# A change to a kernel

A Trainium2 kernel in raw Bass for eight cores. Each change is traced through the code before it is run; then its result is given, and at the end why.

## The inputs

From the reference program:

~~~python
D_MODEL = 1024
BATCH = 1
SEQ = 1024
DEPTH = 1
CHUNK = 64
WINDOW = 128
WIN_CHUNKS = WINDOW // CHUNK
HEAD_DIM = 64
N_Q_HEADS = 8
N_KV_HEADS = 2
Q_PER_KV = N_Q_HEADS // N_KV_HEADS
ATTN_WIDTH = N_Q_HEADS * HEAD_DIM
KV_WIDTH = N_KV_HEADS * HEAD_DIM
ROPE_THETA = 10000.0
CONV_WIDTH = D_MODEL // 2
CONV_K = 3
D_FF = 2816
FFN_RES = 0.5
ALPHA = (2.0 * DEPTH) ** 0.25
BETA = (8.0 * DEPTH) ** -0.25
LN_EPS = 1e-5
N_COND = 9
MAX_OFFSET = 1 << 14
SPLIT_Q = ATTN_WIDTH
SPLIT_K = SPLIT_Q + KV_WIDTH
SPLIT_V = SPLIT_K + KV_WIDTH
SPLIT_CB = SPLIT_V + CONV_WIDTH
SPLIT_CC = SPLIT_CB + CONV_WIDTH
SPLIT_CX = SPLIT_CC + CONV_WIDTH
SPLIT_GA = SPLIT_CX + D_MODEL
IN_WIDTH = SPLIT_GA + D_MODEL
kernel_name = "hybrid_swa_shortconv_macaron_encoder"
~~~

The reference program's inputs, by name, type and shape, before any split over the cores:

~~~text
x: float32 [1, 1024, 1024]
c: float32 [1, 1024]
positions: int32 [1, 1024]
w_cond: float32 [1, 1024, 9216]
b_cond: float32 [1, 9216]
ffn1_w1: float32 [1, 1024, 2816]
ffn1_w3: float32 [1, 1024, 2816]
ffn1_w2: float32 [1, 2816, 1024]
ln1_g: float32 [1, 1024]
ln1_b: float32 [1, 1024]
w_in: float32 [1, 1024, 4352]
attn_sinks: float32 [1, 8]
conv_w: float32 [1, 3, 512]
w_branch_attn: float32 [1, 512, 1024]
w_branch_conv: float32 [1, 512, 1024]
w_out: float32 [1, 1024, 1024]
ln2_g: float32 [1, 1024]
ln2_b: float32 [1, 1024]
ffn2_w1: float32 [1, 1024, 2816]
ffn2_w3: float32 [1, 1024, 2816]
ffn2_w2: float32 [1, 2816, 1024]
ln3_g: float32 [1, 1024]
ln3_b: float32 [1, 1024]
~~~

## The kernel

This version passes the check below. Parts that the changes do not touch are left out, as marked.

~~~python
from contextlib import ExitStack
import concourse.bass as bass
from concourse import mybir
import numpy as np
F32 = mybir.dt.float32
F32R = mybir.dt.float32r
I32 = mybir.dt.int32
ALU = mybir.AluOpType
ACT = mybir.ActivationFunctionType
AX = mybir.AxisListType
P = 128
CORES = 8
D = 1024
# ... lines 14 to 16 left out
HALO = CHUNK
KEYS = HALO + TOK
BAND = 2 * CHUNK
KD = D // P
D_FF = 2816
# ... lines 22 to 24 left out
GROUP = Q_HEADS // KV_HEADS
# ... lines 26 to 29 left out
N_COND = 9
ALPHA = 2.0 ** 0.25
FFN_RES = 0.5
# ... lines 33 to 37 left out
UNIT = 2048
NB = 512
RAW_SLOTS = 9
WARM_UP = 3
SPLIT_SLOTS = 4
AHEAD = 2
FF_CHUNKS = [NB] * (D_FF // NB) + [D_FF % NB]
N_CHUNKS = len(FF_CHUNKS)
TOGETHER = [2, 1]
def ffn_units(first, together):
    gate, up, down, at = [], [], [], first
# ... lines 49 to 68 left out
MIX_PARTS = [("q", 2), ("gate_b", 2), ("kv", 1), ("gate_c", 2), ("conv_x", 2), ("ma0", 2),
             ("ma1", 2), ("mc0", 2), ("mc1", 2), ("a0", 1), ("c0", 1), ("a1", 1), ("c1", 1),
             ("out", 4)]
MIX = {}
for name_, n_ in MIX_PARTS:
    MIX[name_] = list(range(at_, at_ + n_))
    at_ += n_
MIX_END = at_
# ... lines 77 to 83 stand in the diff
def cond_blocks(c):
    if c < KD:
        return [(1, c), (0, c)]
    v, m = divmod(c - KD, KD // 2)
    return [(2 + v, 2 * m), (2 + v, 2 * m + 1)]
N_START = 4 * TOGETHER[0]
START = [("cond", 0), ("cond", 1), ("weight", 0), ("weight", 1), ("cond", 2), ("cond", 3),
         ("weight", 2), ("weight", 3), ("cond", 4), ("cond", 5), ("weight", 4), ("weight", 5),
         ("cond", 6), ("weight", 6), ("weight", 7), ("cond", 7)]
def stream_order():
    order, c = list(START), KD
    after = {}
    with_ffn = 14
    for i in range(with_ffn):
        after[N_START + 2 + i * (FFN1_UNITS - N_START - 2) // with_ffn] = 1
# ... lines 99 to 106 stand in the diff
            order.append(("cond", c))
            c += 1
    assert c == N_COND_UNITS
    return order
STREAM = stream_order()
PLACE = {u: s for s, u in enumerate(STREAM)}
N_ROWS = 6
ROWS_AFTER = {-1: [0, 1], 0: [2, 3], 2: [4], 3: [5]}
T_BCOND = 0
# ... lines 116 to 122 left out
T_EYE = T_MASK + 1
T_ALL = T_EYE + P
TWO_PI = 2.0 * np.pi
CW1 = 6.28125
CW2 = float(np.floor((TWO_PI - CW1) * 2.0 ** 19) / 2.0 ** 19)
CW3 = float(np.float32(TWO_PI - CW1 - CW2))
ROUND = float(1.5 * 2.0 ** 23)
# ... lines 130 to 135 stand in the diff
SCORE_BANK = [4, 6]
ROW_BANK = [0, 2, 4, 6, 0, 2]
FIRST_TILES = [[(k, 0, part) for k in range(4) for part in range(2)]
               + [(k, 1, part) for part in range(2) for k in range(4)]
# ... lines 140 to 144 left out
GROW_BANK = [0, 5, 0]
def encoder_block(nc, stream, c_row, x_t, x_main, x_halo, table, pos, out):
    with ExitStack() as ctx:
        def sem(name):
            return ctx.enter_context(nc.semaphore(name))
        at = [nc.sbuf_base + (-nc.sbuf_base) % 32]
        def place(name, shape, dt=F32, offset=None):
            size = 4 * int(np.prod(shape[1:]))
            size += (-size) % 32
            if offset is None:
                offset = at[0]
                at[0] += size
            t = nc.alloc_sbuf_tensor_at(name, shape, dt, offset=offset)
            return t, offset + size
        raw, _ = place("raw", [P, RAW_SLOTS, UNIT])
        w_hi, _ = place("w_hi", [P, SPLIT_SLOTS, UNIT], F32R)
        w_lo, _ = place("w_lo", [P, RAW_SLOTS, UNIT], F32R, nc.sbuf_base + (-nc.sbuf_base) % 32)
        h_a, _ = place("h_a", [P, KD, 2 * P], F32R)
        h_b, _ = place("h_b", [P, KD, P], F32R)
        h_full, _ = place("h_full", [P, KD, KEYS])
        silu_c, _ = place("silu_c", [P, D])
        xm, _ = place("xm", [P, D])
        pre, _ = place("pre", [P, D])
        ln_rows, _ = place("ln_rows", [P, N_ROWS, D])
        grow, _ = place("grow", [P, D])
        tab, _ = place("tab", [P, T_ALL])
        pos_i, _ = place("pos_i", [P, 2], I32)
        pos_f, _ = place("pos_f", [P, 2])
        mod, _ = place("mod", [P, N_COND, KD])
        base, _ = place("base", [P, 2, KD])
        coef0, _ = place("coef0", [P, 2, KD])
# ... lines 176 to 182 stand in the diff
        ang, _ = place("ang", [P, 2, ROPE_HALF])
        turn, _ = place("turn", [P, 2, ROPE_HALF])
        turns, _ = place("turns", [P, 2, ROPE_HALF])
        cos_t, _ = place("cos_t", [P, 2, ROPE_HALF])
        sin_t, _ = place("sin_t", [P, 2, ROPE_HALF])
        nsin_t, _ = place("nsin_t", [P, 2, ROPE_HALF])
        soft, _ = place("soft", [P, 6, Q_HEADS])
        warm, _ = place("warm", [P, 1])
        shared = at[0]
        g_a, o = place("g_a", [P, 2, NB // P, 2 * P], F32R, shared)
# ... lines 193 to 199 left out
        ffn_end = o
        hi_start, _ = place("hi_start", [P, SPLIT_SLOTS, UNIT], F32R, ffn_end)
# ... lines 202 to 232 left out
        pre_h, o = place("pre_h", [HALO, D], F32, o)
        y_s, o = place("y_s", [HALO, D], F32, o)
        end = o
        prob, o = place("prob", [P, Q_HEADS, BAND], F32, late)
        prob_t, o = place("prob_t", [P, Q_HEADS, P], F32, o)
        mg_t, o = place("mg_t", [P, NB], F32, o)
        end = max(end, o)
        sig_c, _ = place("sig_c", [P, D], F32, t2_at)
# ... lines 241 to 247 stand in the diff
            i = SPLIT_NO[w]
            if SPLIT_SLOTS <= i < N_START:
                return hi_start[:, i - SPLIT_SLOTS, :]
            return w_hi[:, i % SPLIT_SLOTS, :]
        eye = tab[:, T_EYE:T_EYE + P]
        eye_h = tab[0:HALO, T_EYE:T_EYE + HALO]
        has_halo = tab[:, T_HASHALO:T_HASHALO + 1]
# ... lines 255 to 260 stand in the diff
        silu_c_done = sem("silu_c_done")
        rows_mm, rows_read = sem("rows_mm"), sem("rows_read")
        coef_done, h_made, h_hi, h_ready = sem("coef_done"), sem("h_made"), sem("h_hi"), sem("h_ready")
        silu_done, gate_moved, gate_sum, silu_h_done, up_moved = (
            sem("silu_done"), sem("gate_moved"), sem("gate_sum"), sem("silu_h_done"), sem("up_moved"))
        g_done, gh_done, g_turned, g_hi, g_ready = (sem("g_done"), sem("gh_done"), sem("g_turned"),
                                                    sem("g_hi"), sem("g_ready"))
        gate_made, grow_mm, grow_ready = sem("gate_made"), sem("grow_mm"), sem("grow_ready")
        y_half, y_moved, var_done, std_done, xn_done, xn_turned = (
            sem("y_half"), sem("y_moved"), sem("var_done"), sem("std_done"), sem("xn_done"),
            sem("xn_turned"))
        varh_done, stdh_done, xnh_done, xnh_turned = (sem("varh_done"), sem("stdh_done"),
                                                      sem("xnh_done"), sem("xnh_turned"))
        hh_made, hh_ready = sem("hh_made"), sem("hh_ready")
        angles_done, trig_done = sem("angles_done"), sem("trig_done")
        q_roped, k_roped, kh_roped, v_read, kv_moved, v_halo = (
            sem("q_roped"), sem("k_roped"), sem("kh_roped"), sem("v_read"), sem("kv_moved"),
            sem("v_halo"))
        qk_turned, qk_read, scores_mm, max_done, exp_done, sums_done, prob_done = (
            sem("qk_turned"), sem("qk_read"), sem("scores_mm"), sem("max_done"),
            sem("exp_done"), sem("sums_done"), sem("prob_done"))
        prob_turned, probt_read, av_mm, at_hi, at_ready = (
            sem("prob_turned"), sem("probt_read"), sem("av_mm"), sem("at_hi"), sem("at_ready"))
        gc_read, gc_moved, cx_moved, u_done, uh_done, gb_read = (
            sem("gc_read"), sem("gc_moved"), sem("cx_moved"), sem("u_done"), sem("uh_done"),
            sem("gb_read"))
        u_turned, ut_read, tap_done, conv_done, cv_hi, cv_ready = (
            sem("u_turned"), sem("ut_read"), sem("tap_done"), sem("conv_done"), sem("cv_hi"),
            sem("cv_ready"))
        sig_done, mg_done, mg_turned, mg_hi, mg_ready = (
            sem("sig_done"), sem("mg_done"), sem("mg_turned"), sem("mg_hi"), sem("mg_ready"))
        y_ready = sem("y_ready")
        dve_step = sem("dve_step")
# ... lines 294 to 310 stand in the diff
                if s == len(START):
                    sp.dma_start(pos_i[:, :], pos).then_inc(pos_in, 16)
                    sp.dma_start(xm[:, :], x_main).then_inc(xm_in, 16)
# ... lines 314 to 319 stand in the diff
                sp.dma_start(out[:, cols], xm[:, cols]).then_inc(stored, 16)
            sp.wait_ge(stored, 32)
        @block.tensor
        def _(pe):
            def products(dst, a, b, hi, lo, first, last):
                pe.matmul(dst, a, hi, start=first, stop=False)
                pe.matmul(dst, b, hi, start=False, stop=False)
                return pe.matmul(dst, a, lo, start=False, stop=last)
# ... lines 328 to 330 left out
            def split_parts(w, cols):
                return (hi_tile(w)[:, cols],
                        w_lo[:, PLACE[("weight", w)] % RAW_SLOTS, cols])
            def plain_tile(w, kk, bank, k):
                s = PLACE[("weight", w)]
                slot = s % RAW_SLOTS
                if kk == 0:
                    pe.wait_ge(raw_in[slot], 16 * (s // RAW_SLOTS + 1))
                mm = pe.matmul(ps[:, bank, :], h_full[:, k, 0:P],
                               raw[:, slot, kk * NB:(kk + 1) * NB], start=(k == 0),
                               stop=(k == KD - 1))
                if kk == UNIT // NB - 1:
                    mm.then_inc(unit_mm, 1)
            def unit_tile(units, i, kk, bank, width, a, b, halo):
# ... lines 345 to 348 left out
                first, last = k == 0, k == len(units) * depth - 1
                hi, lo = split_parts(w, slice(kk * width, (kk + 1) * width))
                mm = products(ps[:, bank, 0:width], a[:, k, 0:P], b[:, k, :], hi, lo, first, last)
                if halo is not None:
                    mm = halo_products(ps[:, halo, 0:width], a[:, k, P:2 * P], hi, lo, first, last)
                if kk == depth - 1:
                    mm.then_inc(unit_mm, 1)
# ... lines 356 to 375 left out
            def turn_g(f, j):
                pe.wait_ge(g_done, f * N_CHUNKS + j + 1)
                if f == 0:
                    pe.wait_ge(gh_done, j + 1)
                for t in range(FF_CHUNKS[j] // P):
                    cols = slice(t * P, (t + 1) * P)
                    mm = pe.transpose(ps[:, TURN_BANK[f][j], cols], g[:, cols], eye)
                if f == 0:
                    for t in range(FF_CHUNKS[j] // P):
                        mm = pe.transpose(ps[:, TURN_BANK[f][j] + 1, t * HALO:(t + 1) * HALO],
                                          g_h[:, t * P:(t + 1) * P], eye_h)
                mm.then_inc(g_turned, 1)
            def down_unit(f, j, i, own=True, halo=True):
                w = FFN[f][2][j][i]
# ... lines 390 to 402 stand in the diff
                                               hi, lo, first, last)
                    if final and own:
# ... lines 405 to 421 stand in the diff
                                      col[:, k:k + 1].broadcast_to([P, P]), eye)
                return mm
# ... lines 424 to 429 stand in the diff
                def halo(bank):
                    return bank + 1 if f == 0 else None
                for k, j, part in FIRST_TILES[f]:
                    i, kk = divmod(k, UNIT // NB)
                    units, bank = ((gate[j], GATE_BANK[f][j]), (up[j], UP_BANK[f][j]))[part]
                    ready(k)
                    if units[i] in PLAIN:
                        plain_tile(units[i], kk, bank, k)
                    else:
                        unit_tile(units, i, kk, bank, NB, h_a, h_b, halo(bank))
                for j in range(first, N_CHUNKS):
                    last = j - 1 if j > first else 0
                    pe.wait_ge(silu_done, done + last + 1)
                    if f == 0:
                        pe.wait_ge(gate_sum, last + 1)
                        if j == GATE_ROW_CHUNK[f] + 1:
                            pe.wait_ge(grow_ready, 1)
                    bank = GATE_BANK[f][j]
                    project(gate[j], bank, FF_CHUNKS[j], halo=halo(bank),
                            between=(lambda: turn_g(f, 0)) if j == first else None)
                    if j == first == 2:
                        turn_g(f, 1)
                    pe.wait_ge(g_done, done + last + 1)
                    if f == 0:
                        pe.wait_ge(g_ready, last + 1)
                    bank = UP_BANK[f][j]
                    project(up[j], bank, FF_CHUNKS[j], halo=halo(bank))
                    if j == GATE_ROW_CHUNK[f]:
# ... lines 458 to 464 stand in the diff
                        for i in range(0 if j == first else j - 1, j):
                            down_unit(f, i, 0)
                            down_unit(f, i, 1)
                        turn_g(f, j)
# ... lines 469 to 478 stand in the diff
                    down_unit(f, last, 0, own=False)
            def turn_norm(i):
                pe.wait_ge(xn_done, i + 1)
                for k in range(KD):
                    mm = pe.transpose(ps[:, k // 4, (k % 4) * P:(k % 4 + 1) * P],
                                      pre[:, k * P:(k + 1) * P], eye)
                    if k % 4 == 3:
                        mm.then_inc(xn_turned, 1)
            def ln_row(r):
                row(ROW_BANK[r], tab[:, T_LN + r * KD:T_LN + (r + 1) * KD]).then_inc(rows_mm, 1)
# ... lines 489 to 495 left out
            pe.wait_ge(raw_in[PLACE[("weight", 0)]], 16)
# ... lines 497 to 501 left out
            project_plain(MIX["q"], 3, ready=lambda k: pe.wait_ge(h_made, KD + k + 1))
            pe.wait_ge(xnh_done, 1)
            for k in range(KD):
                mm = pe.transpose(ps[:, 2, k * HALO:(k + 1) * HALO], pre_h[:, k * P:(k + 1) * P],
                                  eye_h)
            mm.then_inc(xnh_turned, 1)
# ... lines 508 to 525 left out
            for j in range(GROUP):
                for grp in range(KV_HEADS):
                    dims = slice(grp * HEAD_DIM, (grp + 1) * HEAD_DIM)
                    for n in range(TOK // CHUNK):
                        tokens, band = (slice(n * CHUNK, n * CHUNK + CHUNK),
                                        slice(n * CHUNK, n * CHUNK + BAND))
                        mm = pe.matmul(ps[tokens, SCORE_BANK[grp], j * BAND:(j + 1) * BAND],
                                       q_t[dims, j, tokens], k_t[dims, band], start=True, stop=True)
            mm.then_inc(scores_mm, 1)
# ... lines 535 to 543 left out
            for i in range(CONV_TILES):
                mm = pe.transpose(ps[:, 2, i * P:(i + 1) * P], gate_b[:, i * P:(i + 1) * P], eye)
            mm.then_inc(u_turned, 1)
# ... lines 547 to 549 left out
            for h in range(Q_HEADS):
                mm = pe.transpose(ps[:, 5 + h // GROUP, (h % GROUP) * P:(h % GROUP + 1) * P],
                                  prob[:, h, :], eye)
            mm.then_inc(prob_turned, 1)
# ... lines 554 to 556 left out
            for n, values in enumerate((v_band, v_m)):
                tokens = slice(n * CHUNK, (n + 1) * CHUNK)
                for grp in range(KV_HEADS):
                    dims = slice(grp * HEAD_DIM, (grp + 1) * HEAD_DIM)
                    heads = slice(grp * GROUP, (grp + 1) * GROUP)
                    mm = pe.matmul(ps[dims, 3, :].rearrange("p (h t) -> p h t", h=GROUP)
                                   [:, :, tokens], values[:, dims], prob_t[:, heads, tokens],
                                   start=True, stop=True)
            mm.then_inc(av_mm, 1)
# ... lines 566 to 573 left out
            def turn_merged(n, bank):
                pe.wait_ge(mg_done, n + 1)
                for i in range(4):
                    k = 4 * n + i
                    mm = pe.transpose(ps[:, bank, i * P:(i + 1) * P], mg[:, k * P:(k + 1) * P], eye)
                mm.then_inc(mg_turned, 1)
            def out_unit(i):
# ... lines 581 to 584 left out
                for kk in range(4):
                    hi, lo = split_parts(w, slice(kk * NB, (kk + 1) * NB))
                    mm = products(ps[:, Y + n, :], mg_a[:, 4 * kh + kk, :], mg_b[:, 4 * kh + kk, :],
                                  hi, lo, kh == 0 and kk == 0, kh == 1 and kk == 3)
                mm.then_inc(unit_mm, 1)
# ... lines 590 to 593 left out
            pe.wait_ge(grow_ready, 2)
# ... lines 595 to 599 left out
            ready = {**{k: (h_made, 2 * KD + k + 1) for k in range(KD // 2)},
                     **{k: (h_ready, KD + KD // 2 + k // 2 + 1) for k in range(KD // 2, KD)}}
            ffn(1, lambda k: pe.wait_ge(*ready[k]))
        @block.scalar
        def _(act):
            split = 0
            def highs(upto):
                nonlocal split
                while split < len(SPLIT) and SPLIT[split] < upto:
                    s = PLACE[("weight", SPLIT[split])]
                    act.wait_ge(raw_in[s % RAW_SLOTS], 16 * (s // RAW_SLOTS + 1))
                    if split >= N_START:
                        before = split - (SPLIT_SLOTS if split >= N_START + SPLIT_SLOTS else N_START)
                        act.wait_ge(unit_mm, SPLIT[before] + 1)
                    act.activation(hi_tile(SPLIT[split]), raw[:, s % RAW_SLOTS, :], ACT.Copy)\
                        .then_inc(hi_done, 1)
                    split += 1
            def copy(dst, src):
                return act.activation(dst, src, ACT.Copy)
            def read_g(f, j):
# ... lines 620 to 628 stand in the diff
                    hi = copy(g_a[:, j % 2, 0:n, P:P + HALO],
                              ps[:, b + 1, 0:n * HALO].rearrange("p (t c) -> p t c", c=HALO))
                hi.then_inc(g_hi, 1)
            def silu_gate(f, j):
                done, n, b = f * N_CHUNKS + j, FF_CHUNKS[j], GATE_BANK[f][j]
                act.wait_ge(unit_mm, FFN[f][0][j][-1] + 1)
# ... lines 635 to 637 left out
                if f == 0:
                    if j:
                        act.wait_ge(silu_h_done, j)
                    copy(gate_h[:, 0:n], ps[HALO:P, b + 1, 0:n]).then_inc(gate_moved, 1)
            def silu_halo(j):
# ... lines 643 to 647 left out
                act.wait_ge(unit_mm, UP1[j][-1] + 1)
                copy(up_h[:, 0:n], ps[HALO:P, UP_BANK[0][j] + 1, 0:n]).then_inc(up_moved, 1)
            def read_gate_row(i):
                act.wait_ge(grow_mm, i + 1)
# ... lines 652 to 657 stand in the diff
                highs(gate[first][f] + 1)
                for j in range(first):
                    silu_gate(f, j)
                    if f == 0:
                        silu_halo(j)
                    highs(gate[first][-1] + 1 + f * AHEAD)
                for j in range(first):
                    read_g(f, j)
                    highs(gate[first][-1] + 1 + AHEAD)
                for j in range(first, N_CHUNKS):
# ... lines 668 to 672 left out
                    silu_gate(f, j)
                    highs(up[j][-1] + 1 + AHEAD)
                    if f == 0:
                        silu_halo(j)
# ... lines 677 to 683 stand in the diff
                    else:
                        highs(down[j - 1][-1] + 1 + AHEAD)
                        read_g(f, j)
                highs(down[-1][-1] + 1 + AHEAD)
            def root(i, rows, var, done, std_sem):
                act.wait_ge(var, done)
                act.activation(std[rows, i, :], mv[rows, i, 1:2], ACT.Sqrt, bias=tab[rows, T_EPS:T_EPS + 1])\
# ... lines 691 to 707 left out
            def first_input(k):
# ... lines 709 to 713 left out
                copy(h_a[:, k, 0:KEYS], h_full[:, k, :]).then_inc(h_hi, 1)
# ... lines 715 to 726 left out
            act.wait_ge(unit_mm, DOWN1[-1][-1] + 1)
# ... lines 728 to 737 left out
            act.wait_ge(unit_mm, MIX["gate_b"][-1] + 1)
            copy(gate_b[:, :], ps[:, 0, :]).then_inc(gb_read, 1)
            highs(MIX["kv"][-1] + 1 + AHEAD)
            act.wait_ge(unit_mm, MIX["kv"][-1] + 1)
            copy(kv_s[:, :], ps[HALO:P, 6, 0:2 * P]).then_inc(kv_moved, 1)
            act.wait_ge(k_roped, 1)
            copy(v_m[:, :], ps[:, 4, P:2 * P])
            copy(v_band[HALO:P, :], ps[0:CHUNK, 4, P:2 * P]).then_inc(v_read, 1)
            highs(MIX["gate_c"][-1] + 1 + AHEAD)
            act.wait_ge(unit_mm, MIX["gate_c"][-1] + 1)
            copy(gc_s[:, :], ps[HALO:P, 7, :]).then_inc(gc_moved, 1)
            copy(gate_c[:, :], ps[:, 5, :]).then_inc(gc_read, 1)
# ... lines 750 to 752 left out
            copy(k_t[:, 0:HALO], ps[:, 2, P:P + HALO]).then_inc(qk_read, 1)
            highs(MIX["conv_x"][-1] + 1 + AHEAD)
            act.wait_ge(unit_mm, MIX["conv_x"][-1] + 1)
            copy(cx_s[:, :], ps[HALO:P, 0, :]).then_inc(cx_moved, 1)
# ... lines 757 to 776 left out
            def sigmoid(dst, n, part, bank):
                act.wait_ge(unit_mm, MIX[part][-1] + 1)
# ... lines 779 to 783 left out
            copy(cv_a[:, :, :], c_t[:, :, :]).then_inc(cv_hi, 1)
# ... lines 785 to 798 left out
            def read_merged(n, bank):
                act.wait_ge(mg_turned, n + 1)
                copy(mg_a[:, 4 * n:4 * n + 4, :], ps[:, bank, :].rearrange("p (i t) -> p i t", i=4))\
                    .then_inc(mg_hi, 1)
            highs(MIX["a1"][-1] + 1 + AHEAD)
            read_merged(0, 0)
            highs(MIX["out"][0] + 1 + AHEAD)
            read_merged(1, 6)
            highs(MIX["out"][-1] + 1 + AHEAD)
# ... lines 808 to 813 stand in the diff
            at_unit = len(START)
            step = 0
            def mark(ins):
                nonlocal step
                ins.then_inc(dve_step, 1)
                step += 1
                return step
            def after(n):
                dve.wait_ge(dve_step, n)
            def cond_unit(c):
                s = PLACE[("cond", c)]
                slot = s % RAW_SLOTS
                dve.wait_ge(raw_in[slot], 16 * (s // RAW_SLOTS + 1))
                for n, (v, k) in enumerate(cond_blocks(c)):
                    row = raw[:, slot, n * D:(n + 1) * D]
                    dve.scalar_tensor_tensor(out=row, in0=row, scalar=1.0, in1=silu_c[:, :],
                                             op0=ALU.mult, op1=ALU.mult,
                                             accum_out=mod[:, v, k:k + 1]).then_inc(cond_done, 1)
            def first_coef(k):
                dve.wait_ge(cond_done, 2 * k + 2)
                dve.tensor_tensor(coef0[:, :, k:k + 1], mod[:, 0:2, k:k + 1], base[:, :, k:k + 1],
                                  ALU.add).then_inc(coef_done, 1)
# ... lines 836 to 841 left out
            def lows(upto):
                nonlocal at_unit
                end = max([PLACE[("weight", w)] for w in range(min(upto, N_WEIGHTS))]) + 1
                while at_unit < end:
                    kind, n = STREAM[at_unit]
                    at_unit += 1
                    if kind == "cond":
                        cond_unit(n)
                    elif n in SPLIT_NO:
                        low(n)
# ... lines 852 to 858 left out
            def sum_gate(j):
                n = FF_CHUNKS[j]
                dve.wait_ge(gate_moved, j + 1)
                dve.tensor_tensor(gate_h[:, 0:n], ps[0:HALO, GATE_BANK[0][j] + 1, 0:n], gate_h[:, 0:n],
                                  ALU.add).then_inc(gate_sum, 1)
            def gated(f, j):
                n, done = FF_CHUNKS[j], f * N_CHUNKS + j
                dve.wait_ge(silu_done, done + 1)
                dve.wait_ge(unit_mm, FFN[f][1][j][-1] + 1)
# ... lines 868 to 871 left out
                if f == 0:
                    dve.wait_ge(up_moved, j + 1)
                    n1 = mark(dve.tensor_tensor(up_h[:, 0:n], ps[0:HALO, UP_BANK[0][j] + 1, 0:n],
                                                up_h[:, 0:n], ALU.add))
                    dve.wait_ge(silu_h_done, j + 1)
                    after(n1)
                    dve.tensor_tensor(g_h[:, 0:n], sil_h[:, 0:n], up_h[:, 0:n], ALU.mult)\
# ... lines 879 to 884 stand in the diff
                                       g_a[:, s, 0:n, 0:P].bitcast(F32), ALU.subtract)
                if f == 0:
                    lo = dve.tensor_tensor(
                        g_a[:, s, 0:n, P + HALO:2 * P],
# ... lines 889 to 902 stand in the diff
                bias = tab[:, T_LN + (2 * i + 1) * KD:T_LN + (2 * i + 2) * KD]
                dve.wait_ge(cond_done, blocks)
                col = lambda v: tab[:, T_BCOND + v * KD:T_BCOND + (v + 1) * KD]
                n = mark(dve.tensor_tensor(gcol[:, :], mod[:, sc, :], col(sc), ALU.add))
                m = mark(dve.tensor_tensor(mod[:, sh, :], mod[:, sh, :], col(sh), ALU.add))
                after(n)
                n = mark(dve.tensor_scalar(gcol[:, :], gcol[:, :], 1.0, None, ALU.add))
                after(n)
# ... lines 911 to 915 left out
            def ffn(f):
                gate, up, down = FFN[f]
                first = TOGETHER[f]
# ... lines 919 to 927 left out
                lows(gate[first][-1] + 1 + AHEAD)
                for j in range(first, N_CHUNKS):
                    lows(gate[j][-1] + 1 + AHEAD)
                    if f == 0:
                        sum_gate(j)
# ... lines 933 to 940 stand in the diff
                        mark(dve.tensor_scalar(nsin_t[:, :, :], sin_t[:, :, :], -1.0, None, ALU.mult))
                    if j == N_CHUNKS - 1:
                        lows(down[j][-1] + 1)
                        if f == 0:
                            split_g(f, j)
                    else:
# ... lines 947 to 952 stand in the diff
                after(n)
                for t in range(2):
                    n = mark(dve.tensor_scalar(ang[:, t, :], tab[:, T_INV:T_INV + ROPE_HALF],
                                               pos_f[:, t:t + 1], None, ALU.mult))
                after(n)
                for quarter, dst in ((0.25, turn), (0.0, ang)):
                    n = mark(dve.tensor_scalar(turns[:, :, :], ang[:, :, :], 1.0 / TWO_PI, quarter,
# ... lines 960 to 971 left out
                    if quarter:
                        n = mark(dve.tensor_scalar(dst[:, :, :], dst[:, :, :], quarter * TWO_PI, None,
                                                   ALU.add))
                        after(n)
                    last = dve.tensor_scalar(dst[:, :, :], dst[:, :, :], PI_BELOW, -PI_BELOW, ALU.min,
                                             ALU.max)
                    if quarter:
# ... lines 979 to 998 stand in the diff
                after(m)
                dve.tensor_scalar(pre[:, :], pre[:, :], mv[:, 0, 0:1], rstd[:, 0, :], ALU.subtract,
                                  ALU.mult).then_inc(xn_done, 1)
            def split_norm(i):
                for n in range(KD // 2):
                    ks = slice(2 * n, 2 * n + 2)
# ... lines 1005 to 1009 left out
            def residual(i):
                dve.wait_ge(xn_done, i + 1)
                m = mark(dve.tensor_tensor(xm[:, :], pre[:, :], ln_rows[:, 2 * i, :], ALU.mult))
                after(m)
                mark(dve.tensor_tensor(xm[:, :], xm[:, :], ln_rows[:, 2 * i + 1, :], ALU.add))
            def rope(src, dst, rows, t, heads, done):
                n = rows.stop
                halves = src.rearrange("p (h s d) -> p h s d", h=heads, s=2)
# ... lines 1018 to 1026 left out
                after(m)
                dve.tensor_tensor(dst, t1[rows, 0:heads * HEAD_DIM], t2[rows, 0:heads * HEAD_DIM],
                                  ALU.add).then_inc(done, 1)
            dve.wait_ge(tab_in, 16)
            dve.tensor_copy(base[:, 0, :], tab[:, T_BCOND:T_BCOND + KD])
            dve.tensor_scalar(base[:, 1, :], tab[:, T_BCOND + KD:T_BCOND + 2 * KD], 1.0, None, ALU.add)
            n = mark(dve.tensor_scalar(soft[:, 2, :], tab[:, T_SINK:T_SINK + Q_HEADS], -1.0, None,
# ... lines 1034 to 1039 stand in the diff
                    cond_unit(n)
                    first_coef(n)
                for k in made:
                    split_first(k)
                made = [n] if kind == "cond" else []
                if kind == "weight":
                    low(n)
            for k in made:
                split_first(k)
# ... lines 1049 to 1055 stand in the diff
            dve.wait_ge(y_moved, 1)
            n = mark(dve.tensor_tensor(banks, ps[own, YH:YH + 2, :], banks, ALU.add))
            after(n)
            n = mark(dve.tensor_tensor(y_s[:, :], y_s[:, :], grow[own, :], ALU.mult))
            after(n)
            dve.wait_ge(xh_in, 16)
            n = mark(dve.scalar_tensor_tensor(out=pre_h[:, :], in0=xh[:, :], scalar=ALPHA,
                                              in1=y_s[:, :], op0=ALU.mult, op1=ALU.add))
            after(n)
# ... lines 1065 to 1071 stand in the diff
            dve.tensor_scalar(pre_h[:, :], pre_h[:, :], mv[own, 1, 0:1], rstd[own, 1, :],
                              ALU.subtract, ALU.mult).then_inc(xnh_done, 1)
            split_norm(0)
            dve.wait_ge(unit_mm, MIX["q"][-1] + 1)
            dve.wait_ge(hh_made, KD)
            n = mark(dve.tensor_copy(h_a[:, :, P:P + HALO], h_full[:, :, P:KEYS]))
            after(n)
# ... lines 1079 to 1083 left out
            dve.wait_ge(unit_mm, MIX["kv"][-1] + 1)
# ... lines 1085 to 1088 left out
            dve.tensor_tensor(k_h[:, :], ps[own, 6, 0:P], kv_s[:, 0:P], ALU.add).then_inc(v_halo, 1)
# ... lines 1090 to 1094 left out
            dve.tensor_tensor(gc_h[:, :], ps[own, 7, :], gc_s[:, :], ALU.add).then_inc(gc_read, 1)
# ... lines 1096 to 1109 left out
            dve.wait_ge(unit_mm, MIX["conv_x"][-1] + 1)
            dve.wait_ge(gc_read, 2)
            dve.tensor_tensor(u[:, :], ps[:, 3, :], gate_c[:, :], ALU.mult).then_inc(u_done, 1)
# ... lines 1113 to 1115 left out
            dve.tensor_tensor(u_h[:, :], u_h[:, :], gc_h[:, :], ALU.mult).then_inc(uh_done, 1)
# ... lines 1117 to 1147 left out
            def merge(n, a, a_bank, c, c_bank):
                cols = slice(n * NB, (n + 1) * NB)
                dve.wait_ge(sig_done, 3 + n)
                dve.wait_ge(unit_mm, MIX[a][-1] + 1)
                dve.tensor_tensor(mg[:, cols], sig_a[:, cols], ps[:, a_bank, :], ALU.mult)
                dve.wait_ge(unit_mm, MIX[c][-1] + 1)
                m = mark(dve.tensor_tensor(mg_t[:, :], sig_c[:, cols], ps[:, c_bank, :], ALU.mult))
                after(m)
                dve.tensor_tensor(mg[:, cols], mg[:, cols], mg_t[:, :], ALU.add).then_inc(mg_done, 1)
# ... lines 1157 to 1161 left out
            lows(MIX["c1"][-1] + 1)
            merge(0, "a0", 7, "c0", 1)
            lows(MIX["out"][0] + 1)
            split_merged(0, 0)
            merge(1, "a1", 2, "c1", 3)
            lows(MIX["out"][1] + 1)
# ... lines 1168 to 1180 stand in the diff
                                         in1=ln_rows[:, 4, cols], op0=ALU.subtract, op1=ALU.mult)
            dve.wait_ge(std_done, 3)
            m = mark(dve.reciprocal(rstd[:, 0, :], std[:, 0, :]))
            after(m)
            for cols in halves:
                dve.scalar_tensor_tensor(out=xm[:, cols], in0=pre[:, cols], scalar=rstd[:, 0, :],
                                         in1=ln_rows[:, 5, cols], op0=ALU.mult, op1=ALU.add)\
# ... lines 1188 to 1192 left out
def ffn_weights(w1, w3, w2, together):
# ... lines 1194 to 1196 left out
    gate, up = chunks(w1), chunks(w3)
# ... lines 1198 to 1220 left out
def kernel(**inputs):
# ... lines 1222 to 1230 left out
    stream = np.empty((len(STREAM), P, UNIT), f32)
# ... lines 1232 to 1242 left out
    for core in range(CORES):
        mine = x[core * TOK:core * TOK + KEYS]
        own, halo = mine[HALO:], mine[:HALO]
# ... lines 1246 to 1267 left out
~~~

## The check

Each version is built for the chip and then run in the instruction-level simulator with its race detector on. The run must end, and the outputs must be finite and agree with the reference within bounds. A version can fail by a data race, a semaphore race, a deadlock, NaN or inf, wrong values, a read of memory that it has not written, or a refusal by the build. The simulator fills memory that was never written with NaN and refuses most reads of bytes that still belong to an earlier tile. The race detector takes semaphore waits and drains, with what follows from them, as order. Queue order serves between TensorE's matmuls and transposes, except in the row-tile case below; on another engine it does not order a compute instruction's write after an earlier compute instruction's read, whatever the distance. It also counts as data races, when nothing orders them, two engines on one PSUM bank and 32-partition quadrant, reads included; two matmuls from different row tiles of one tiling mode into one bank and quadrant; and two Pool instructions in which different Q7 cores both read or both write the same 16 partitions, the cores being counted from each operand's start partition. A wait on an engine's compute instruction covers its earlier compute instructions. Most reads of SBUF or PSUM bytes last written under another tensor's name are refused, padding included.

## Change 1, to the kernel above

~~~diff
--- before.py
+++ after.py
@@ -77,7 +77,11 @@
 GATE2, UP2, DOWN2, N_WEIGHTS = ffn_units(MIX_END, TOGETHER[1])
 FFN = [(GATE1, UP1, DOWN1), (GATE2, UP2, DOWN2)]
 PLAIN_PARTS = ["q", "gate_b", "ma0", "ma1", "mc0"]
-PLAIN = {w for p in PLAIN_PARTS for w in MIX[p]} | {GATE2[0][0], UP2[0][0], N_WEIGHTS - 1}
+PLAIN = {w for p in PLAIN_PARTS for w in MIX[p]} | {GATE2[0][0], UP2[0][0]}
+TAIL = [N_WEIGHTS - 2, N_WEIGHTS - 1]
+TAIL_PIECES = [(0, 0, 256), (0, 256, 512), (1, 0, 512), (0, 512, 768), (0, 768, 1024),
+               (1, 512, 768), (1, 768, 1024)]
+PLAIN |= set(TAIL)
 SPLIT = [w for w in range(N_WEIGHTS) if w not in PLAIN]
 SPLIT_NO = {w: i for i, w in enumerate(SPLIT)}
 N_COND_UNITS = N_COND * KD // 2
@@ -99,8 +103,7 @@
     for part, n in (("gate_c", 0), ("gate_c", 1), ("conv_x", 0), ("conv_x", 1), ("ma0", 0),
                     ("ma0", 1), ("ma1", 0), ("mc0", 0), ("mc1", 0), ("a1", 0)):
         after[MIX[part][n]] = 1
-    for w in (UP2[0][1], UP2[1][1], UP2[2][1], UP2[3][1]):
-        after[w] = 1
+    after[UP2[1][1]], after[UP2[3][1]], after[DOWN2[4][0]] = 1, 1, 2
     for w in range(N_START, N_WEIGHTS):
         order.append(("weight", w))
         for _ in range(after.get(w, 0)):
@@ -130,6 +133,7 @@
 PI_BELOW = float(np.nextafter(np.float32(np.pi), np.float32(0)))
 Y = 4
 YH = 6
+Y_PARTS = [[(0, 512, Y), (512, 1024, Y + 1)], [(0, 512, Y), (512, 768, Y + 1), (768, 1024, 7)]]
 GATE_BANK = [[0, 4] + [0] * (N_CHUNKS - 2), [2] * N_CHUNKS]
 UP_BANK = [[2, 6] + [2] * (N_CHUNKS - 2), [3] * N_CHUNKS]
 TURN_BANK = [UP_BANK[0], [6] * N_CHUNKS]
@@ -176,7 +180,7 @@
         coef, _ = place("coef", [P, 2, 2, KD])
         gcol, _ = place("gcol", [P, KD])
         gate_col, _ = place("gate_col", [P, 3, KD])
-        stats, _ = place("stats", [P, 2, 12])
+        stats, _ = place("stats", [P, 2, 6 * len(Y_PARTS[1])])
         mv, _ = place("mv", [P, 2, 2])
         std, _ = place("std", [P, 2, 1])
         rstd, _ = place("rstd", [P, 2, 1])
@@ -241,7 +245,7 @@
         mg_a, _ = place("mg_a", [P, KD, P], F32R, gc_at)
         mg_b, _ = place("mg_b", [P, KD, P], F32R, gch_at)
         mg, _ = place("mg", [P, D], F32, late)
-        g_t, o = place("g_t", [P, FF_CHUNKS[-1] // P, P], F32, ffn_end)
+        g_t, o = place("g_t", [P, 2 * len(TAIL), P], F32, ffn_end)
         assert end <= nc.sbuf_usable_end, (end, nc.sbuf_usable_end)
         ps = ctx.enter_context(nc.psum_tensor("ps", [P, 8, NB], F32))
         def hi_tile(w):
@@ -255,6 +259,7 @@
         raw_in = [sem(f"raw_in{i}") for i in range(RAW_SLOTS)]
         tab_in, c_in = sem("tab_in"), sem("c_in")
         xt_in, xm_in, xh_in, pos_in = sem("xt_in"), sem("xm_in"), sem("xh_in"), sem("pos_in")
+        tail_in = [sem(f"tail_in{i}") for i in range(len(TAIL_PIECES))]
         stored = sem("stored")
         hi_done, lo_done, cond_done, unit_mm = (sem("hi_done"), sem("lo_done"), sem("cond_done"),
                                                 sem("unit_mm"))
@@ -294,17 +299,19 @@
         block = ctx.enter_context(nc.Block())
         @block.sync
         def _(sp):
-            def load_unit(s):
+            def slot_free(s):
                 if s >= RAW_SLOTS:
                     kind, n = STREAM[s - RAW_SLOTS]
                     if kind == "weight":
                         sp.wait_ge(unit_mm, n + 1)
                     else:
                         sp.wait_ge(cond_done, 2 * n + 2)
+            def load_unit(s):
+                slot_free(s)
                 sp.dma_start(raw[:, s % RAW_SLOTS, :], stream[s]).then_inc(raw_in[s % RAW_SLOTS], 16)
             sp.dma_start(tab[:, :], table).then_inc(tab_in, 16)
             sp.dma_start(silu_c[:, :], c_row.to_broadcast([P, D])).then_inc(c_in, 16)
-            for s in range(len(STREAM)):
+            for s in range(len(STREAM) - len(TAIL)):
                 load_unit(s)
                 if s == 0:
                     sp.dma_start(h_full[:, :, :], x_t).then_inc(xt_in, 16)
@@ -314,6 +321,14 @@
                 if s == len(START) + RAW_SLOTS + 1:
                     sp.wait_ge(unit_mm, N_START)
                     sp.dma_start(xh[:, :], x_halo).then_inc(xh_in, 16)
+            def tail_columns(t, lo, hi):
+                return t.rearrange("p (t d) -> p t d", d=D)[:, :, lo:hi]
+            for w in TAIL:
+                slot_free(PLACE[("weight", w)])
+            for piece, (i, lo, hi) in enumerate(TAIL_PIECES):
+                s = PLACE[("weight", TAIL[i])]
+                sp.dma_start(tail_columns(raw[:, s % RAW_SLOTS, :], lo, hi),
+                             tail_columns(stream[s], lo, hi)).then_inc(tail_in[piece], 16)
             for n in range(2):
                 cols = slice(n * NB, (n + 1) * NB)
                 sp.wait_ge(y_ready, n + 1)
@@ -390,13 +405,13 @@
                 pe.wait_ge(g_ready, f * N_CHUNKS + j + 1)
                 pe.wait_ge(lo_done, SPLIT_NO[w] + 1)
                 final = w == FFN[f][2][-1][-1]
-                for n in range(2):
+                for n, (c0, c1, bank) in enumerate(Y_PARTS[f]):
                     for t in range(2):
                         tile = 2 * i + t
-                        hi, lo = split_parts(w, slice(t * D + n * NB, t * D + (n + 1) * NB))
+                        hi, lo = split_parts(w, slice(t * D + c0, t * D + c1))
                         first, last = j == 0 and tile == 0, final and t == 1
                         if own:
-                            mm = products(ps[:, Y + n, :], g_a[:, j % 2, tile, 0:P],
+                            mm = products(ps[:, bank, 0:c1 - c0], g_a[:, j % 2, tile, 0:P],
                                           g_b[:, j % 2, tile, :], hi, lo, first, last)
                         if halo and f == 0:
                             mm = halo_products(ps[:, YH + n, :], g_a[:, j % 2, tile, P:2 * P],
@@ -405,17 +420,26 @@
                         mm.then_inc(y_half, 1)
                 if f == 1 or halo:
                     mm.then_inc(unit_mm, 1)
-            def last_down_plain():
-                w = N_WEIGHTS - 1
-                s = PLACE[("weight", w)]
-                pe.wait_ge(g_ready, 2 * N_CHUNKS)
-                pe.wait_ge(raw_in[s % RAW_SLOTS], 16 * (s // RAW_SLOTS + 1))
-                for n in range(2):
-                    for t in range(2):
-                        mm = pe.matmul(ps[:, Y + n, :], g_t[:, t, :],
-                                       raw[:, s % RAW_SLOTS, t * D + n * NB:t * D + (n + 1) * NB],
-                                       start=False, stop=(t == 1))
-                    mm.then_inc(y_half, 1)
+            def tail_piece(piece):
+                i, lo, hi = TAIL_PIECES[piece]
+                s = PLACE[("weight", TAIL[i])]
+                c0, bank = next((c0, bank) for c0, c1, bank in Y_PARTS[1] if c0 <= lo < c1)
+                pe.wait_ge(g_ready, 2 * N_CHUNKS - 1 + i)
+                pe.wait_ge(tail_in[piece], 16)
+                for t in range(2):
+                    mm = pe.matmul(ps[:, bank, lo - c0:hi - c0], g_t[:, 2 * i + t, :],
+                                   raw[:, s % RAW_SLOTS, t * D + lo:t * D + hi],
+                                   start=False, stop=(i == 1 and t == 1))
+                return mm
+            def last_downs():
+                tail_piece(0)
+                tail_piece(1)
+                tail_piece(2).then_inc(y_half, 1)
+                gate_half_row(1)
+                tail_piece(3)
+                tail_piece(4)
+                tail_piece(5).then_inc(y_half, 1)
+                tail_piece(6).then_inc(y_half, 1)
             def row(bank, col):
                 for k in range(KD):
                     mm = pe.transpose(ps[:, bank + k // 4, (k % 4) * P:(k % 4 + 1) * P],
@@ -424,6 +448,13 @@
             def gate_row(i):
                 pe.wait_ge(gate_made, i + 1)
                 row(GROW_BANK[i], gate_col[:, i, :]).then_inc(grow_mm, 1)
+            def gate_half_row(n):
+                pe.wait_ge(gate_made, 3 + n)
+                for k in range(4):
+                    mm = pe.transpose(ps[:, GROW_BANK[2] + n, k * P:(k + 1) * P],
+                                      gate_col[:, 2, 4 * n + k:4 * n + k + 1].broadcast_to([P, P]),
+                                      eye)
+                mm.then_inc(grow_mm, 1)
             def ffn(f, ready):
                 gate, up, down = FFN[f]
                 done, first = f * N_CHUNKS, TOGETHER[f]
@@ -458,7 +489,9 @@
                         if f == 0:
                             pe.wait_ge(silu_done, j + 1)
                             pe.wait_ge(gate_sum, j + 1)
-                        gate_row(2 * f)
+                            gate_row(0)
+                        else:
+                            gate_half_row(0)
                     if j < N_CHUNKS - 1:
                         if j == first == 2:
                             pe.wait_ge(g_ready, 2)
@@ -469,10 +502,10 @@
                 last = N_CHUNKS - 1
                 down_unit(f, last - 1, 0, halo=False)
                 turn_g(f, last)
-                down_unit(f, last - 1, 1, halo=False)
                 if f == 1:
-                    last_down_plain()
+                    last_downs()
                 else:
+                    down_unit(f, last - 1, 1, halo=False)
                     down_unit(f, last, 0, halo=False)
                     down_unit(f, last - 1, 0, own=False)
                     down_unit(f, last - 1, 1, own=False)
@@ -620,9 +653,12 @@
                 n, b = FF_CHUNKS[j] // P, TURN_BANK[f][j]
                 act.wait_ge(g_turned, f * N_CHUNKS + j + 1)
                 if f == 1 and j == N_CHUNKS - 1:
-                    copy(g_t[:, :, :], ps[:, b, 0:n * P].rearrange("p (t c) -> p t c", c=P))\
+                    copy(g_t[:, 2:4, :], ps[:, b, 0:n * P].rearrange("p (t c) -> p t c", c=P))\
                         .then_inc(g_ready, 1)
                     return
+                if f == 1 and j == N_CHUNKS - 2:
+                    copy(g_t[:, 0:2, :], ps[:, b, 2 * P:].rearrange("p (t c) -> p t c", c=P))
+                    n = 2
                 hi = copy(g_a[:, j % 2, 0:n, 0:P],
                           ps[:, b, 0:n * P].rearrange("p (t c) -> p t c", c=P))
                 if f == 0:
@@ -652,6 +688,9 @@
                 b = GROW_BANK[i]
                 copy(grow[:, :].rearrange("p (b n) -> p b n", b=2), ps[:, b:b + 2, :])\
                     .then_inc(grow_ready, 1)
+            def read_half_row(n):
+                act.wait_ge(grow_mm, 3 + n)
+                copy(grow[:, n * NB:(n + 1) * NB], ps[:, GROW_BANK[2] + n, :]).then_inc(grow_ready, 1)
             def ffn(f):
                 gate, up, down = FFN[f]
                 first = TOGETHER[f]
@@ -677,7 +716,10 @@
                     if j == N_CHUNKS - 1:
                         load_root_table()
                     if j == GATE_ROW_CHUNK[f]:
-                        read_gate_row(2 * f)
+                        if f == 0:
+                            read_gate_row(0)
+                        else:
+                            read_half_row(0)
                     if j == N_CHUNKS - 1:
                         highs(down[j][-1] + 1)
                         read_g(f, j)
@@ -808,6 +850,7 @@
             root(0, slice(0, P), var_done, 2, std_done)
             modulate(1)
             ffn(1)
+            read_half_row(1)
             root(0, slice(0, P), var_done, 3, std_done)
         @block.vector
         def _(dve):
@@ -879,6 +922,8 @@
                         .then_inc(gh_done, 1)
             def split_g(f, j):
                 n, b, s = FF_CHUNKS[j] // P, TURN_BANK[f][j], j % 2
+                if f == 1 and j == N_CHUNKS - 2:
+                    n = 2
                 dve.wait_ge(g_hi, f * N_CHUNKS + j + 1)
                 lo = dve.tensor_tensor(g_b[:, s, 0:n, :],
                                        ps[:, b, 0:n * P].rearrange("p (t c) -> p t c", c=P),
@@ -889,14 +934,15 @@
                         ps[:, b + 1, 0:n * HALO].rearrange("p (t c) -> p t c", c=HALO),
                         g_a[:, s, 0:n, P:P + HALO].bitcast(F32), ALU.subtract)
                 lo.then_inc(g_ready, 1)
-            def gate_column(i, factor):
+            def gate_column(i, factor, first=0, end=KD):
                 v = (2, 5, 8)[i]
-                dve.wait_ge(cond_done, (v + 1) * KD)
-                n = mark(dve.tensor_tensor(gate_col[:, i, :], mod[:, v, :],
-                                           tab[:, T_BCOND + v * KD:T_BCOND + (v + 1) * KD], ALU.add))
+                dve.wait_ge(cond_done, v * KD + end)
+                n = mark(dve.tensor_tensor(gate_col[:, i, first:end], mod[:, v, first:end],
+                                           tab[:, T_BCOND + v * KD + first:T_BCOND + v * KD + end],
+                                           ALU.add))
                 after(n)
-                dve.tensor_scalar(gate_col[:, i, :], gate_col[:, i, :], factor, None, ALU.mult)\
-                    .then_inc(gate_made, 1)
+                dve.tensor_scalar(gate_col[:, i, first:end], gate_col[:, i, first:end], factor, None,
+                                  ALU.mult).then_inc(gate_made, 1)
             def norm_coefs(i, blocks):
                 sc, sh = (4, 3) if i == 0 else (7, 6)
                 gain = tab[:, T_LN + 2 * i * KD:T_LN + (2 * i + 1) * KD]
@@ -933,8 +979,10 @@
                         if j == 3:
                             angles()
                     if j == GATE_ROW_CHUNK[f]:
-                        gate_column(2 * f, FFN_RES)
-                    lows(up[j][-1] + 1 + AHEAD)
+                        gate_column(2 * f, FFN_RES, 0, KD if f == 0 else KD // 2)
+                    if f == 1 and j == 3:
+                        residual(1)
+                    lows(up[j][-1] + 1 + (1 if f == 1 and j == N_CHUNKS - 1 else AHEAD))
                     gated(f, j)
                     if f == 0 and j == 4:
                         dve.wait_ge(trig_done, 1)
@@ -947,6 +995,8 @@
                         lows(down[j - 1][-1] + 1 + AHEAD)
                         split_g(f, j)
                 lows(down[-1][-1] + 1 + (0 if f == 0 else AHEAD))
+                if f == 1:
+                    gate_column(2, FFN_RES, KD // 2, KD)
             def angles():
                 dve.wait_ge(pos_in, 16)
                 n = mark(dve.tensor_copy(pos_f[:, :], pos_i[:, :]))
@@ -979,20 +1029,20 @@
                         after(mark(last))
                     else:
                         last.then_inc(angles_done, 1)
-            def norm_sums(i, halves):
-                dve.wait_ge(grow_ready, i + 1)
-                marks = []
-                for n, (ready, count) in enumerate(halves):
-                    cols = slice(n * NB, (n + 1) * NB)
+            def norm_sums(parts):
+                for n, (lo, hi, bank, gate, ready, count) in enumerate(parts):
+                    cols = slice(lo, hi)
+                    dve.wait_ge(grow_ready, gate)
                     dve.wait_ge(ready, count)
-                    m = mark(dve.tensor_tensor(pre[:, cols], ps[:, Y + n, :], grow[:, cols], ALU.mult))
+                    m = mark(dve.tensor_tensor(pre[:, cols], ps[:, bank, 0:hi - lo],
+                                               grow[:, cols], ALU.mult))
                     after(m)
                     m = mark(dve.scalar_tensor_tensor(out=pre[:, cols], in0=xm[:, cols], scalar=ALPHA,
                                                       in1=pre[:, cols], op0=ALU.mult, op1=ALU.add))
                     after(m)
                     m = mark(dve.bn_stats(stats[:, 0, 6 * n:6 * n + 6], pre[:, cols]))
                 after(m)
-                dve.bn_aggr(mv[:, 0, :], stats[:, 0, :]).then_inc(var_done, 1)
+                dve.bn_aggr(mv[:, 0, :], stats[:, 0, 0:6 * len(parts)]).then_inc(var_done, 1)
             def norm_apply(i):
                 dve.wait_ge(std_done, i + 1)
                 m = mark(dve.reciprocal(rstd[:, 0, :], std[:, 0, :]))
@@ -1034,6 +1084,7 @@
                                        ALU.mult))
             after(n)
             dve.wait_ge(silu_c_done, 1)
+            halves = [slice(n * NB, (n + 1) * NB) for n in range(2)]
             made = []
             for kind, n in START:
                 if kind == "cond":
@@ -1049,7 +1100,7 @@
             ffn(0)
             norm_coefs(0, 40)
             dve.wait_ge(xm_in, 16)
-            norm_sums(0, ((y_half, 1), (y_half, 2)))
+            norm_sums([(*Y_PARTS[0][n], 1, y_half, 1 + n) for n in range(2)])
             own = slice(0, HALO)
             banks = y_s[:, :].rearrange("p (b n) -> p b n", b=2)
             norm_apply(0)
@@ -1065,7 +1116,7 @@
             for i in range(2):
                 n = mark(dve.bn_stats(stats[own, 1, 6 * i:6 * i + 6], pre_h[:, i * NB:(i + 1) * NB]))
             after(n)
-            dve.bn_aggr(mv[own, 1, :], stats[own, 1, :]).then_inc(varh_done, 1)
+            dve.bn_aggr(mv[own, 1, :], stats[own, 1, 0:12]).then_inc(varh_done, 1)
             dve.wait_ge(stdh_done, 1)
             n = mark(dve.reciprocal(rstd[own, 1, :], std[own, 1, :]))
             after(n)
@@ -1168,13 +1219,12 @@
             split_merged(1, 6)
             norm_coefs(1, 64)
             lows(MIX["out"][-1] + 1 + AHEAD)
-            norm_sums(1, ((unit_mm, MIX["out"][2] + 1), (unit_mm, MIX["out"][3] + 1)))
+            norm_sums([(*Y_PARTS[0][n], 2, unit_mm, MIX["out"][2 + n] + 1) for n in range(2)])
             norm_apply(1)
             split_norm(1)
             ffn(1)
-            residual(1)
-            norm_sums(2, ((y_half, 3), (y_half, 4)))
-            halves = [slice(n * NB, (n + 1) * NB) for n in range(2)]
+            norm_sums([(lo, hi, bank, 3 + lo // NB, y_half, 3 + n)
+                       for n, (lo, hi, bank) in enumerate(Y_PARTS[1])])
             dve.wait_ge(var_done, 3)
             for cols in halves:
                 dve.scalar_tensor_tensor(out=pre[:, cols], in0=pre[:, cols], scalar=mv[:, 0, 0:1],
~~~

### Trace

1. Hunks in order.
 - PLAIN gains N_WEIGHTS-2; TAIL and TAIL_PIECES are new.
 - Cond units move in STREAM.
 - Y_PARTS puts the f=1 columns 768:1024 in bank 7.
 - `stats` grows to 18 floats per row, `g_t` to four tiles.
 - Seven `tail_in` semaphores are added.
 - SP holds back the last two units and loads them in seven pieces.
 - `down_unit` follows Y_PARTS. `last_downs` and `gate_half_row` replace `last_down_plain` and the third `gate_row`.
 - ACT: `read_g` and `read_half_row`.
 - DVE: `split_g`, a ranged `gate_column`, an earlier `residual(1)`, `norm_sums(parts)`, slices for `bn_aggr`, and `halves` moved up.

2. Stream. D_FF = 2816 gives five chunks of 512 and one of 256. The PE order at the end of f=1 is D3_0, D3_1, G5, U5, D4_0, then the two tail units. `ffn_units` is partly left out, but the `unit_mm` thresholds of n+1 need this numbering, so TAIL = [D4_1, D5_0]. Is every cond unit still placed? Four additions were removed and 1+1+2 = 4 are added. Units 32 and 33 follow UP2[1][1] and UP2[3][1]; 34 and 35 follow D4_0. The last places are U4_0, U4_1, D3_0, D3_1, G5, U5, D4_0, c34, c35, T0, T1, so TAIL is exactly the last two and `range(len(STREAM) - len(TAIL))` drops nothing else.

3. Slots. T0 reuses the slot of U4_0 (nine places back) and T1 that of U4_1. `slot_free` waits for `unit_mm` past those, which PE reaches in j=4, before any tail work. c34 and c35 wait for G4_0 and G4_1. Neither threshold depends on the tail. Does a waiter need the missing `unit_mm` increments of the two tail units? `slot_free` never looks at a tail unit, `highs` walks SPLIT only, and `gated` waits for UP units. The largest real wait stays below the tail.

4. Tail bytes. `tail_columns` views a slot as [P, 2, 1024]. T0 gets 0:256, 256:512, 512:768, 768:1024; T1 gets 0:512, 512:768, 768:1024: full and disjoint. Each DMA has its own semaphore, waited at 16. The matmul reads `raw[:, s % RAW_SLOTS, t * D + lo:t * D + hi]`, exactly the piece's two runs. Earlier bytes in the slot were written as `w_lo`, but the DMA rewrites them under `raw` before the read. Their last readers are the U4 matmuls, which wait on the low split; `unit_mm` therefore covers ACT, DVE and PE.

5. Banks of the accumulation. Pieces map as: 0 → bank 4, 0:256; 1 → bank 4, 256:512; 2 → all of bank 4; 3 and 5 → bank 5, 0:256; 4 and 6 → bank 7, 0:256. `down_unit(1, 0, 0)` opens each of banks 4, 5, 7 with `start` at tile 0. The Trainium skill's PSUM page says a first matmul clears the flags of its whole bank; each bank has only one group, so no partial sum is lost. Later pieces use start=False on set bits. Is bank 7 still being read from MIX? Its last printed use is `merge(0, "a0", 7, ...)`. The first f=1 down waits for `g_ready` from a DVE split much later, so that read is over. TURN_BANK[1] is 6, the gate and up banks are 2 and 3, and the gate row uses 0 and 1, so bank 7 is free.

6. `g_t`. In `read_g(1, 4)` columns 256:512 of bank 6 go to g_t[:, 0:2]: tiles 2 and 3 of chunk 4, what D4_1 multiplies. Then n = 2 and `g_a` gets tiles 0 and 1, enough for `down_unit(1, 4, 0)`. The first copy has no increment; does PE see it? PE waits `g_ready` at 2·6-1+0 = 11, the increment of DVE's `split_g(1, 4)`, which waited for `g_hi`, raised by the ACT copy after it. T1 waits 12, from ACT's last copy. Could ACT's increment meet 11 first? ACT needs `g_turned` 12, and `turn_g(1, 5)` comes after `down_unit(1, 4, 0)`, which itself waits 11. Ordered. The same wait keeps the turn into bank 6 behind both readers of chunk 4. The extra 1 KiB lies at `ffn_end`, under `hi_start` (32 KiB, used at the start); the MIX layout there is left out, but no FFN2 line shown uses MIX scratch.

7. Gate row. `cond_blocks(33)` ends at v=8, k=3, so `cond_done` is 68 = 8·8+4, the first half's wait. Cond 33 stands after UP2[3][1], the same place as the old last cond unit, so the unchanged GATE_ROW_CHUNK[1] (its value is left out) still finds it executed. The second half waits 72. At j=5, `lows(up[5]+1+1)` stops at D4_0, then `gated`; `lows(down[5][-1]+1)` runs c34 and c35; `gate_column` follows. `gate_made` goes 1, 2, 3, 4; `grow_mm` 1..4; `grow_ready` 1..4. `gate_half_row(n)` waits 3+n and `read_half_row(n)` 3+n. All agree.
 Overwriting `grow`: the chain DVE → PE → ACT starts after `norm_sums` for norm 1, so its reads are done. ACT reads bank 1 while PE writes 5 or 7: no shared bank.

8. Cycle in the tail? PE waits for `gate_made` 4, which DVE gives without waiting for the tail. ACT's `read_half_row(1)` precedes the root for `var_done` 3, and DVE needs `grow_ready` 4 before that. The order is consistent on all three queues.

9. `residual(1)` at j=3. It waits for `xn_done` 2, already given by `norm_apply(1)`, reads `pre`, and marks its first write, followed by `after(m)`. The read of `pre` is thus ended before `norm_sums` overwrites it. The second write of `xm` is unwaited there, but `norm_sums` makes a later mark and waits for it before it reads `xm`; a larger `dve_step` covers it. PE only reads `pre`. Rows 2 and 3 of `ln_rows` are filled in left-out lines; ROWS_AFTER and banks 4..7 for them fit only the opening, since FFN1 fills those banks.

10. `norm_sums`. Tuples unpack to six. Norm 0: banks 4, 5, gate 1, `y_half` 1, 2. Norm 1: gate 2, `unit_mm` at out[2] and out[3], as before. Norm 2: (0,512,4) gate 3, `y_half` 3; (512,768,5) gate 4, `y_half` 4; (768,1024,7) gate 4, `y_half` 5. PE gives `y_half` after pieces 2, 5, 6, and by then no PE write to the bank being read remains. Norms 0 and 1 aggregate 12 floats, norm 2 all 18, and the halo 0:12, so no unwritten float is read. The parts have 512, 256 and 256 elements: does the aggregate weight them? The Trainium skill does not say; six floats per part leave room for counts of each half, and the result is right if they are used.

11. `halves` is set before the START loop and read at the end. `rope`'s `halves` is a local of its own; a rebinding in left-out lines cannot be seen. The 7 extra semaphores leave the total, about 100, under the 256 on the core, of which some are reserved.

12. No ordering, bank or count fault is found. The riskiest new access is PE's read of `g_t[:, 0:2]`, closed by `g_ready` 11 through `dve.wait_ge(g_hi, ...)`. What remains is the weighting of unequal parts in `bn_aggr`, which would show as wrong values. A pass is forecast.

Verdict before the run: it passes the check (chance of passing: 88 in 100).

### Result

The version passed the check. It also gave the right result on a Trainium2 chip.

## Why change 1 passed

A near version failed with a data race:

~~~text
PsumBankConflict: PSUM bank conflict (core 0): DVE READ(ps) and the earlier PE WRITE(ps) both use PSUM bank 5, partitions 0-31, and nothing orders them: the earlier instruction is PE instruction #1591 and engine DVE is only synchronized with PE instructions through #1589.
Prior Instruction I-2254 :  PE Matmult out=[dt.float32@ps_set+2816:[[4096, 128], [1, 256]]] in=[dt.float32@raw_49_set+1792:[[18432, 128], [1, 256]], dt.float32@g_t_125_set+384:[[512, 128], [1, 128]]] start_tensor_calc=False stop_tensor_calc=True tile_size=(128, 128) tile_position=(0, 0)  update:S[y_half]++1
[cut]
~~~

From that version to this one (the hunks that bear on the fault; 2 others are left out):

~~~diff
--- before.py
+++ after.py
@@ -80,7 +80,6 @@
 PLAIN = {w for p in PLAIN_PARTS for w in MIX[p]} | {GATE2[0][0], UP2[0][0]}
 TAIL = [N_WEIGHTS - 2, N_WEIGHTS - 1]
-TAIL_PIECES = [(0, 0, 256), (0, 256, 512), (1, 0, 512), (0, 512, 1024), (1, 512, 768),
-               (1, 768, 1024)]
-LAST_SUMS = [(0, 512), (512, 768), (768, 1024)]
+TAIL_PIECES = [(0, 0, 256), (0, 256, 512), (1, 0, 512), (0, 512, 768), (0, 768, 1024),
+               (1, 512, 768), (1, 768, 1024)]
 PLAIN |= set(TAIL)
 SPLIT = [w for w in range(N_WEIGHTS) if w not in PLAIN]
@@ -135,4 +134,5 @@
 Y = 4
 YH = 6
+Y_PARTS = [[(0, 512, Y), (512, 1024, Y + 1)], [(0, 512, Y), (512, 768, Y + 1), (768, 1024, 7)]]
 GATE_BANK = [[0, 4] + [0] * (N_CHUNKS - 2), [2] * N_CHUNKS]
 UP_BANK = [[2, 6] + [2] * (N_CHUNKS - 2), [3] * N_CHUNKS]
@@ -406,11 +406,11 @@
                 pe.wait_ge(lo_done, SPLIT_NO[w] + 1)
                 final = w == FFN[f][2][-1][-1]
-                for n in range(2):
+                for n, (c0, c1, bank) in enumerate(Y_PARTS[f]):
                     for t in range(2):
                         tile = 2 * i + t
-                        hi, lo = split_parts(w, slice(t * D + n * NB, t * D + (n + 1) * NB))
+                        hi, lo = split_parts(w, slice(t * D + c0, t * D + c1))
                         first, last = j == 0 and tile == 0, final and t == 1
                         if own:
-                            mm = products(ps[:, Y + n, :], g_a[:, j % 2, tile, 0:P],
+                            mm = products(ps[:, bank, 0:c1 - c0], g_a[:, j % 2, tile, 0:P],
                                           g_b[:, j % 2, tile, :], hi, lo, first, last)
                         if halo and f == 0:
@@ -424,12 +424,11 @@
                 i, lo, hi = TAIL_PIECES[piece]
                 s = PLACE[("weight", TAIL[i])]
-                n = lo // NB
+                c0, bank = next((c0, bank) for c0, c1, bank in Y_PARTS[1] if c0 <= lo < c1)
                 pe.wait_ge(g_ready, 2 * N_CHUNKS - 1 + i)
                 pe.wait_ge(tail_in[piece], 16)
                 for t in range(2):
-                    mm = pe.matmul(ps[:, Y + n, lo - n * NB:hi - n * NB], g_t[:, 2 * i + t, :],
+                    mm = pe.matmul(ps[:, bank, lo - c0:hi - c0], g_t[:, 2 * i + t, :],
                                    raw[:, s % RAW_SLOTS, t * D + lo:t * D + hi],
-                                   start=False, stop=(i == 1 and t == 1),
-                                   skip_group_check=(lo > NB))
+                                   start=False, stop=(i == 1 and t == 1))
                 return mm
             def last_downs():
@@ -439,6 +438,7 @@
                 gate_half_row(1)
                 tail_piece(3)
-                tail_piece(4).then_inc(y_half, 1)
+                tail_piece(4)
                 tail_piece(5).then_inc(y_half, 1)
+                tail_piece(6).then_inc(y_half, 1)
             def row(bank, col):
                 for k in range(KD):
@@ -1031,10 +1031,9 @@
                         last.then_inc(angles_done, 1)
             def norm_sums(parts):
-                for n, (cols, gate, ready, count) in enumerate(parts):
-                    first = cols.start
-                    bank = slice(first % NB, first % NB + cols.stop - first)
+                for n, (lo, hi, bank, gate, ready, count) in enumerate(parts):
+                    cols = slice(lo, hi)
                     dve.wait_ge(grow_ready, gate)
                     dve.wait_ge(ready, count)
-                    m = mark(dve.tensor_tensor(pre[:, cols], ps[:, Y + first // NB, bank],
+                    m = mark(dve.tensor_tensor(pre[:, cols], ps[:, bank, 0:hi - lo],
                                                grow[:, cols], ALU.mult))
                     after(m)
@@ -1221,10 +1220,10 @@
             norm_coefs(1, 64)
             lows(MIX["out"][-1] + 1 + AHEAD)
-            norm_sums([(halves[n], 2, unit_mm, MIX["out"][2 + n] + 1) for n in range(2)])
+            norm_sums([(*Y_PARTS[0][n], 2, unit_mm, MIX["out"][2 + n] + 1) for n in range(2)])
             norm_apply(1)
             split_norm(1)
             ffn(1)
-            norm_sums([(slice(lo, hi), 3 + lo // NB, y_half, 3 + n)
-                       for n, (lo, hi) in enumerate(LAST_SUMS)])
+            norm_sums([(lo, hi, bank, 3 + lo // NB, y_half, 3 + n)
+                       for n, (lo, hi, bank) in enumerate(Y_PARTS[1])])
             dve.wait_ge(var_done, 3)
             for cols in halves:
~~~

The easiest place to break was the overlap added at the end. DVE sums columns 512:768 while PE still multiplies the last piece, columns 768:1024. The check counts two engines on one PSUM bank and quadrant as a race even at disjoint columns, and the PSUM skill page says such pairs collide on trn2.

`Y_PARTS` puts 768:1024 in bank 7. `tail_piece(5)` raises `y_half` to 4 after the last write to bank 5. Only bank 7 is written after that, and DVE reads bank 7 only at `y_half` 5.

The near version kept both parts in bank `Y + n` = 5. Its message names `ps_set+2816` = 5·512 + 256, `raw_49_set+1792` = 1024 + 768 and `g_t_125_set+384` = tile 3. That is the second matmul of piece `(1, 768, 1024)`, PE #1591. DVE was synchronized only through #1589, most likely the second matmul of `(1, 512, 768)`, which carried the previous increment. The DVE read is then likely the sum of 512:768, since the printed part of the message does not name its columns, and the sum of 768:1024 waits for the increment that #1591 itself carries.

Splitting `(0, 512, 1024)` in two keeps each matmul within one bank. `down_unit` opens bank 7 with its own `start`, so the later `start=False` pieces add to the right sums.

The trace in hindsight. The forecast was right. Step 10 decided it: `y_half` 3, 4 and 5 each follow the last PE write to banks 4, 5 and 7. Step 5 supplied the piece-to-bank map. Step 12 ranked the read of `g_t[:, 0:2]` as riskiest, while the near version failed at the bank split. The correct output settles step 10's doubt about `bn_aggr` with parts of 512, 256 and 256 elements. Steps 2 (unit numbering), 6 (the MIX layout), 7 (the value of `GATE_ROW_CHUNK[1]`), 9 (when `ln_rows` 2 and 3 are filled) and 11 (no rebinding of `halves`) rested partly on left-out lines; the pass is consistent with each.

To carry over. When a PSUM result is consumed in finer pieces while TensorE still writes the rest, check that each separately signalled piece has its own bank, because disjoint columns of one bank and quadrant still conflict.
